# A change to a kernel

A Trainium2 kernel in raw Bass. Each change is traced through the code before it is run; then its result is given, and at the end why.

## The inputs

From the reference program:

~~~python
D_MODEL = 1024
BATCH = 1
SEQ = 128
DEPTH = 2
DEC_BATCH = 1
DEC_SEQ = 512
PAST_LEN = 256
GRID_W = 64
N_MIXERS = 2
N_GLA_LAYERS = (DEPTH + 1) // 2
N_DIFF_LAYERS = DEPTH // 2
GLA_HEADS = 4
GLA_DK = D_MODEL // 2 // GLA_HEADS
GLA_DV = D_MODEL // GLA_HEADS
GLA_HK = GLA_HEADS * GLA_DK
GLA_HV = GLA_HEADS * GLA_DV
GLA_RANK = 16
GLA_TAU = 16.0
GLA_CHUNK = 64
DIFF_HEADS = 8
DIFF_DH = D_MODEL // DIFF_HEADS // 2
DIFF_DV = 2 * DIFF_DH
ROPE_THETA = 10000.0
Q_BLOCK = 128
D_FF = (((8 * D_MODEL + 2) // 3 + 255) // 256) * 256
EPS = 1e-6
kernel_name = 'hybrid_gla_diffattn_diffusion_step'
_drawn_inputs = setup_inputs
def setup_inputs(seed: int = 0) -> dict:
    key = jax.random.key(seed)
    ks = iter(jax.random.split(key, 40))
    f32 = jnp.float32
    def nrm(shape, scale):
        return jax.random.normal(next(ks), shape, f32) * scale
    D = D_MODEL
    NG, ND = N_GLA_LAYERS, N_DIFF_LAYERS
    return {
        'x_prompt': nrm((BATCH, SEQ, D), 1.0),
        'x_sample': nrm((DEC_BATCH, DEC_SEQ, D), 1.0),
        'state_gla_fwd': nrm((DEC_BATCH, NG, GLA_HEADS, GLA_DK, GLA_DV), 1.0),
        'state_gla_bwd': nrm((DEC_BATCH, NG, GLA_HEADS, GLA_DK, GLA_DV), 1.0),
        'cache_diff_k': nrm((DEC_BATCH, ND, PAST_LEN, DIFF_HEADS, 2, DIFF_DH), 1.0),
        'cache_diff_v': nrm((DEC_BATCH, ND, PAST_LEN, DIFF_HEADS, DIFF_DV), 1.0),
        'c': nrm((DEC_BATCH, D), 1.0),
        'c_ctx': nrm((D,), 1.0),
        'w_ada': nrm((DEPTH, D, 6 * D), 0.5 * D ** -0.5),
        'b_ada': nrm((DEPTH, 6 * D), 0.01),
        'g_mix_norm': 1.0 + nrm((DEPTH, D), 0.02),
        'g_ffn_norm': 1.0 + nrm((DEPTH, D), 0.02),
        'w_gla_in': nrm((NG, D, 2 * GLA_HK + 2 * GLA_HV), D ** -0.5),
        'w_gla_g1': nrm((NG, 2, D, GLA_RANK), D ** -0.5),
        'w_gla_g2': nrm((NG, 2, GLA_RANK, GLA_HK), GLA_RANK ** -0.5),
        'b_gla_g': nrm((NG, 2, GLA_HK), 0.1),
        'g_gla_head': 1.0 + nrm((NG, GLA_DV), 0.02),
        'w_gla_out': nrm((NG, GLA_HV, D), GLA_HV ** -0.5),
        'w_diff_qkv': nrm((ND, D, 3 * D), D ** -0.5),
        'lam_q': nrm((ND, 2, DIFF_DH), 0.1),
        'lam_k': nrm((ND, 2, DIFF_DH), 0.1),
        'g_diff_head': 1.0 + nrm((ND, DIFF_DV), 0.02),
        'w_diff_out': nrm((ND, DIFF_HEADS * DIFF_DV, D), (DIFF_HEADS * DIFF_DV) ** -0.5),
        'w_ffn_gate': nrm((DEPTH, D, D_FF), D ** -0.5),
        'w_ffn_up': nrm((DEPTH, D, D_FF), D ** -0.5),
        'w_ffn_down': nrm((DEPTH, D_FF, D), D_FF ** -0.5),
        'g_final': 1.0 + nrm((D,), 0.02),
    }
def setup_inputs(seed=0):
    import zlib
    import numpy as np
    out = dict(_drawn_inputs(seed))
    spreads = {}
    factors = {'state_gla_fwd': 8.0,
     'state_gla_bwd': 8.0,
     'g_ffn_norm': 7.358,
     'g_gla_head': 8.0,
     'lam_k': 7.208,
     'g_diff_head': 64.0,
     'g_final': 7.78,
     'cache_diff_k': 3.278}
    for name, (base, spread) in spreads.items():
        noise = np.random.default_rng([zlib.crc32(name.encode()), seed]).standard_normal(out[name].shape)
        drawn = base * np.exp(spread * noise) if base else spread * noise
        out[name] = __import__('jax').numpy.asarray(drawn.astype(out[name].dtype))
    for name, factor in factors.items():
        out[name] = (out[name] * factor).astype(out[name].dtype)
    return out
~~~

## The kernel

This version passes the check below. Parts that the changes do not touch are left out, as marked.

~~~python
import math
from contextlib import ExitStack
import concourse.bass as bass
from concourse import mybir
F32 = mybir.dt.float32
F32R = mybir.dt.float32r
ALU = mybir.AluOpType
ACT = mybir.ActivationFunctionType
AX_X = mybir.AxisListType.X
P = 128
D = 1024
KD = D // P
# ... lines 13 to 40 left out
def program(nc, x_prompt, x_sample, state_f, state_b, cache_k, cache_v, c, c_ctx, w_ada, b_ada, g_mix, g_ffn,
# ... lines 42 to 44 left out
    with ctx:
# ... lines 46 to 216 left out
        FIRST_STEPS = ["Zf", "Zb", "Af", "VT0", "Tf", "VT1", "Ab", "Tb"]
        STEPS = ["Zf", "Oa", "Ob", "Zb", "OT0", "Af", "OT1", "VT0", "Tf", "VT1", "Ab", "Tb"]
        LAST_STEPS = ["Oa", "Ob", "OT0", "OT1"]
# ... lines 220 to 330 left out
        def _(pool):
# ... lines 332 to 344 left out
            for h in range(GH):
                blocks = ada_blocks_of(h)
                if h == 0:
                    pool.wait_ge(a_first_in[KD - 1], 16)
                ada_block(blocks[0])
# ... lines 350 to 359 left out
                for b in blocks[1:]:
# ... lines 361 to 395 left out
        def _(pe):
# ... lines 397 to 404 left out
            def gemm(pair, slot, kt, hi, lo, gaps={}, arrive=None):
# ... lines 406 to 408 left out
                for k in range(kt):
# ... lines 410 to 414 left out
                    for f in gaps.get(k, ()):
                        f()
            def gemm_both(pair, arrive, gaps={}):
# ... lines 418 to 420 left out
                for k in range(KD):
# ... lines 422 to 426 left out
                    for f in gaps.get(k, ()):
# ... lines 428 to 487 left out
            def gates(h, d, name):
                if not (isinstance(h, int) and h == 0 and d == 0):
                    pe.wait_ge(work_free, step(h, name))
                for s in range(2):
                    mm = pe.matmul(work2[:, s, 0:HALF], g2_head(h, d), z1[:, s * HALF:(s + 1) * HALF],
                                   start=True, stop=True)
                mm.then_inc(work_mm, 1)
            def g2_head(h, d):
                return g2[:, d, h * DK:(h + 1) * DK]
            def five(h, name, pieces):
                pe.wait_ge(work_free, step(h, name))
                for t in range(NT):
                    mm = pe.transpose(work_t[:, t * P:(t + 1) * P], pieces(t), ident[:, :])
                mm.then_inc(work_mm, 1)
            def scores(h, d, name):
                pe.wait_ge(kd_ready, 2 * h + d + 1)
                pe.wait_ge(qd_ready, 2 * h + d + 1)
                pe.wait_ge(work_free, step(h, name))
                for t in range(NT):
                    mm = pe.matmul(work_t[:, t * P:(t + 1) * P], k_d[d][:, t * P:(t + 1) * P],
                                   q_d[d][:, t * P:(t + 1) * P], start=True, stop=True)
                mm.then_inc(work_mm, 1)
            def k_end_turn(h, d, name):
                pe.wait_ge(ke_ready, 2 * h + d + 1)
                five(h, name, lambda t: za[d][:, t * P:(t + 1) * P])
            def v_turn(h, j, name):
                pe.wait_ge(acc_free[j], 3 * h + 2)
                five(h, name, lambda t: v_t[:, t * P:(t + 1) * P])
            def kv_sums(h, d, batch):
                pe.wait_ge(work_free, step(h, ("Tf", "Tb")[d]) + 1)
                pe.wait_ge(work_free, step(h, "VT1") + 1)
                for i in range(2 * batch, min(2 * batch + 2, NDS)):
                    n = (DS_F, DS_B)[d][i]
                    number = 2 * NDS * h + NDS * d + 2 * batch
                    if number:
                        pe.wait_ge(st_upd, number)
                    mm = pe.matmul(spare[:, i % 2, :], k_end[:, n // 2, n % 2, :], v_tok[:, n // 2, :],
                                   start=True, stop=True)
                mm.then_inc(ds_mm, 1)
            def outputs(h, part):
                pe.wait_ge(attn_ready, h)
                pe.wait_ge(st_upd, 2 * NDS * h)
                pe.wait_ge(st_in, 32 * h)
                pe.wait_ge(work_free, step(h, "Oa" if part == 0 else "Ob"))
                for t in (range(4) if part == 0 else (4,)):
                    r = t % 4
                    inter = [(d, cc) for d in range(2) for cc in range(2) if state_in(d, 2 * t + cc) is not None]
                    pe.matmul(work[:, r, :], attn[:, t * P:(t + 1) * P], v_tok[:, t, :], start=True, stop=False,
                              skip_group_check=True)
                    for i, (d, cc) in enumerate(inter):
                        mm = pe.matmul(work[cc * CH:(cc + 1) * CH, r, :],
                                       q_d[d][:, t * P + cc * CH:t * P + (cc + 1) * CH],
                                       state_in(d, 2 * t + cc), start=False, stop=(i == len(inter) - 1),
                                       skip_group_check=True)
                mm.then_inc(work_mm, 1)
            def o_turn(h, j, name):
                pe.wait_ge(o_scaled, h)
                five(h, name, lambda t: o_tok[:, t, j * P:(j + 1) * P])
            pe.wait_ge(g1l, 1)
            pe.wait_ge(lo_ready, 1)
            for k in range(KD):
                pe.wait_ge(h_ready, k + 1)
                head_q = tile_products(0, k, KD, h_hi_k, h_lo_k)
                for n, (w, a) in enumerate(((g1_hi, h_hi), (g1_hi, h_lo), (g1_lo, h_hi))):
                    for s in range(2):
                        mm = pe.matmul(acc[1][0:2 * RANK, s, 0:HALF], w[:, k, :], a[:, k, s * HALF:(s + 1) * HALF],
                                       start=(k == 0 and n == 0), stop=(k == KD - 1 and n == 2))
            head_q.then_inc(unit_mm, 1)
            mm.then_inc(g1_mm, 1)
            pe.wait_ge(z1_ready, 1)
            def gla_head(h):
                first = isinstance(h, int) and h == 0
                def old(f):
                    return [] if first else [f]
# ... lines 562 to 571 stand in the diff
                            f()
# ... lines 573 to 592 stand in the diff
                kv_sums(GH - 1, 1, batch)
                if batch < 4:
                    ada_chunk(ADA_TAIL, batch)
            outputs(GH, 0)
            ada_turn(ADA_TAIL)
            outputs(GH, 1)
            for q in range(4):
                ada_chunk(ADA_TAIL + 1, q)
            o_turn(GH, 0, "OT0")
            o_turn(GH, 1, "OT1")
            ada_turn(ADA_TAIL + 1)
            for q in range(4):
                ada_chunk(ADA_TAIL + 2, q)
            def projection(first, l, extra=()):
                def one(i, peel):
                    def arrive(k):
                        pe.wait_ge(ol_ready, KD * l + k + 1)
                    gemm(first + i, 0, KD, h_hi_k, h_lo_k, {}, arrive if peel else None)
                    gemm(first + i, 1, KD, h_hi_k, h_lo_k, {0: extra} if peel else {})
                one(0, True)
                with pe.Fori(1, KD // 2) as i:
                    one(i, False)
            def ffn(layer, n, beside=None):
                for half in range(2):
                    first = FFN[layer] + half * FHALF
                    if half == 0:
                        gaps = {k: [lambda q=q: ada_chunk(beside, q)] for q, k in enumerate((0, 2, 4, 6))} if beside else {}
                        gemm_both(first, lambda k: pe.wait_ge(h_ready, KD * n + k + 1), gaps)
                        if beside:
                            ada_turn(beside)
                    with pe.Fori(1 - half, HT) as i:
                        gemm(first + i, 0, KD, h_hi_k, h_lo_k)
                        gemm(first + i, 1, KD, h_hi_k, h_lo_k)
                    def down(i, peel):
                        def arrive(k):
                            pe.wait_ge(hidl_ready, HT * (2 * layer + half) + k + 1)
                        for slot in range(2):
                            gemm(first + HT + i, slot, HT, lambda k: hid_hi[:, k, :], lambda k: hid_lo[:, k, :], {},
                                 arrive if peel and slot == 0 else None)
                    down(0, True)
                    with pe.Fori(1, KD // 2) as i:
                        down(i, False)
            def ada_whole(b):
                for q in range(4):
                    ada_chunk(b, q)
                ada_turn(b)
            projection(GLA_OUT, 0, [lambda: ada_turn(ADA_TAIL + 2)])
            sum_squares(1)
            ada_whole(ADA_NORM1)
            ffn(0, 1, ADA_NORM1 + 1)
            sum_squares(2)
            ada_whole(ADA_NORM2)
            def begin(g, name):
                b = buf_of(name)
                if count_of(g, name):
                    pe.wait_ge(buf_free[b], count_of(g, name))
                return bufs[b]
            def split_mul(out, whi, wlo, ahi, alo, start=True, stop=True):
                pe.matmul(out, whi, ahi, start=start, stop=False)
                pe.matmul(out, whi, alo, start=False, stop=False)
                return pe.matmul(out, wlo, ahi, start=False, stop=stop)
            def rotate(g, name, src):
                j = 0 if src is q_f else 1
                pair, slot = dif_unit(g, j)
                out = begin(g, name)
                pe.wait_ge(acc_free[slot], pair + 1)
                if g == 0:
                    pe.wait_ge(dif_in, 16 * 5)
                pe.matmul(out[:, 0:NS], rot[:, :], src[:, 0:NS], start=True, stop=True).then_inc(buf_mm[buf_of(name)], 1)
            def turn(g, name, tiles):
                out = begin(g, name)
                for t, tile in enumerate(tiles):
                    mm = pe.transpose(out[:, t * P:(t + 1) * P], tile, ident[:, :])
                mm.then_inc(buf_mm[buf_of(name)], 1)
            def prepare(g):
                pair, slot = dif_unit(g, 2)
                def v_turn():
                    pe.wait_ge(acc_free[slot], pair + 1)
                    turn(g, "VT", [v_f[:, t * P:(t + 1) * P] for t in range(NT)])
# ... lines 672 to 674 left out
                def ada_rows():
                    out = begin(g, "AD")
                    for q in range(4):
                        mm = ada_chunk(ADA_DIF + g, q, out)
                    mm.then_inc(buf_mm[buf_of("AD")], 1)
# ... lines 680 to 683 left out
                return {0: [lambda: rotate(g, "Rq", q_f)], 1: [lambda: rotate(g, "Rk", k_f)], 2: [ada_rows],
                        3: [v_turn], 4: [k_turn], 5: [lambda: turn(g, "KT", [k_f[:, NS:T]])], 6: [ada_columns]}
# ... lines 686 to 741 left out
            def dif_gemm(h, j, gaps):
# ... lines 743 to 748 left out
                for k in range(KD):
# ... lines 750 to 752 left out
                    for f in gaps.get(k, ()):
# ... lines 754 to 756 left out
            for h in range(1, AH):
                gaps = core(h - 1)
                for j in range(3):
                    dif_gemm(h, j, gaps[j])
            for gaps in core(AH - 1):
                for k in range(KD):
                    for f in gaps.get(k, ()):
# ... lines 764 to 778 left out
        def _(act):
# ... lines 780 to 814 left out
                    act.activation(h_hi[:, k, :], h_f[k % 2][:, :], ACT.Copy).then_inc(hh_ready, 1)
            def ada_rows(b):
                act.wait_ge(ada_mm, 4 * b + 4)
                act.activation(a_row[0:2, :], misc[0:2, :], ACT.Copy).then_inc(ada_row, 1)
            act.wait_ge(vecs_ready, 2)
            act.activation(cond[:, :, 0], vecs[:, C_S:C_S + KD], ACT.Silu)
            act.activation(cond[:, :, 1], vecs[:, C_P:C_P + KD], ACT.Silu).then_inc(cond_ready, 1)
            for k in range(KD):
                act.wait_ge(x_tr, k + 1)
                act.activation(x[:, k, 0:NS], acc[k % 2][:, 0, :], ACT.Copy).then_inc(x_ready, 1)
                act.activation(x[:, k, NS:T], acc[k % 2][:, 1, 0:NP], ACT.Copy).then_inc(x_ready, 1)
                squares(0, k, lambda: act.wait_ge(x_ready, 2 * k + 2))
            norm_inv_sqrt(0, 0)
            split_hi(0, 0)
            act.wait_ge(gla_in_sem, 16 * 6)
            act.activation(g1_hi[:, :, :], g1_raw[:, :, :], ACT.Copy).then_inc(g1h, 1)
            act.wait_ge(ada_mm, 16)
            act.activation(a_first_row[0:2, 0:1024].rearrange("p (b n) -> p b n", b=2), work2[0:2, :, :], ACT.Copy)
            act.activation(a_first_row[0:2, 1024:2048].rearrange("p (b n) -> p b n", b=2), side[0:2, :, :], ACT.Copy)\
                .then_inc(ada_row, 4)
            modulate(0)
            act.wait_ge(zero_set, 2)
            act.wait_ge(g1_mm, 1)
            act.activation(z1[0:2 * RANK, :].rearrange("p (s n) -> p s n", s=2), acc[1][0:2 * RANK, :, 0:HALF],
                           ACT.Copy).then_inc(z1_ready, 1)
            def gate_logs(h, d, name):
                i = 2 * h + d
                act.wait_ge(work_mm, step(h, name) + 1)
                if not (isinstance(h, int) and h == 0):
                    act.wait_ge(work_mm, step(h - 1, ("Tf", "Tb")[d]) + 1)
                act.activation(za[d][:, :].rearrange("p (s n) -> p s n", s=2), work2[:, :, 0:HALF], ACT.Identity,
                               bias=vecs[:, bias_col(h, d)]).then_inc(work_free, 1)
                act.wait_ge(work_free, step(h, name) + 1)
                act.activation(zb[d][:, :], za[d][:, :], ACT.Abs).then_inc(z_step, 1)
                act.wait_ge(z_step, 3 * i + 1)
                act.activation(zb[d][:, :], zb[d][:, :], ACT.Exp, scale=-1.0).then_inc(z_step, 1)
                act.wait_ge(z_step, 3 * i + 2)
                act.activation(zb[d][:, :], zb[d][:, :], ACT.Ln, bias=1.0).then_inc(z_step, 1)
            def bias_col(h, d):
                return slice(B_G + 4 * d + h, B_G + 4 * d + h + 1)
            def decays(h, d):
                i = 2 * h + d
                act.wait_ge(scanned, i + 1)
                act.activation(za[d][:, :], zb[d][:, :], ACT.Exp, scale=1.0 / TAU).then_inc(e_ready, 1)
                act.activation(zb[d][:, :], zb[d][:, :], ACT.Exp, scale=-1.0 / TAU).then_inc(e_ready, 1)
            def read_acc(pair, slot, dst, func, src=None):
                src = acc[slot] if src is None else src
                act.wait_ge(unit_mm, unit(pair, slot) + 1)
                return act.activation(dst.rearrange("p (s n) -> p s n", s=2), src[:, :, 0:HALF], func)\
                    .then_inc(acc_free[slot], 1)
            def k_end_read(h, d, name):
                act.wait_ge(work_mm, step(h, name) + 1)
                if isinstance(h, int) and h == 0 and d == 0:
                    act.wait_ge(zero_set, 3)
                for cc in range(2):
                    rows = slice(cc * CH, (cc + 1) * CH)
                    op = act.activation(k_end[rows, :, cc, :], work_t[rows, :].rearrange("p (t n) -> p t n", t=NT),
                                        ACT.Copy)
                op.then_inc(work_free, 1)
            def o_squares(h, part):
                act.wait_ge(work_free, step(h, "Oa" if part == 0 else "Ob") + 1)
                for t in (range(4) if part == 0 else (4,)):
                    if NT * (h - 1) + t:
                        act.wait_ge(o_sq, NT * (h - 1) + t)
                    act.activation(sq_dump[:, :], o_tok[:, t, :], ACT.Square, accum_out=small[:, t:t + 1])\
                        .then_inc(o_sq, 1)
            def o_rstd(h):
                act.wait_ge(on_step, 4 * (h - 1) + 1)
                act.activation(small[:, 16:16 + NT], small[:, 8:8 + NT], ACT.Ln).then_inc(on_act, 1)
                act.wait_ge(on_act, 2 * (h - 1) + 1)
                act.activation(small[:, 16:16 + NT], small[:, 16:16 + NT], ACT.Exp, scale=-0.5).then_inc(on_act, 1)
            def gla_head(h):
                first = isinstance(h, int) and h == 0
# ... lines 888 to 901 stand in the diff
                ada_rows(blocks[0])
                gate_logs(h, 1, "Zb")
                split_hi(p + 1, 1)
                read_acc(p, 1, k_t[:, :], ACT.Copy)
                decays(h, 0)
                split_hi(p + 2, 0)
                if not first:
                    act.wait_ge(work_mm, step(h - 1, "VT1") + 1)
# ... lines 910 to 921 stand in the diff
                read_acc(p + 2, 1, r_s[:, 1, :], ACT.Silu)
                k_end_read(h, 1, "Tb")
            for h in range(GH):
                gla_head(h)
            ada_rows(ADA_TAIL)
            o_squares(GH, 0)
            o_squares(GH, 1)
            o_rstd(GH)
            ada_rows(ADA_TAIL + 1)
            def split_o(l, last_unit, tile_ready):
                act.wait_ge(unit_mm, last_unit)
                for k in range(KD):
                    tile_ready(k)
                    act.activation(h_hi[:, k, :], o_buf[:, k, :], ACT.Copy).then_inc(oh_ready, 1)
            split_o(0, unit(GLA_OUT, 0), lambda k: act.wait_ge(work_free, step(GH, "OT1") + 1))
            def projection(first, n, after):
                def one(i, last):
                    split_hi(first + i, 1)
                    if last:
                        after()
                    else:
                        split_hi(first + i + 1, 0)
                for i in range(KD // 2):
                    one(i, i == KD // 2 - 1)
                    for s in range(2):
                        k = 2 * i + s
                        squares(n, k, lambda: act.wait_ge(acc_free[s], first + i + 1))
                split_hi(first + KD // 2, 1)
            def ffn(layer, n, last_split, beside=None):
                for half in range(2):
                    first = FFN[layer] + half * FHALF
                    done = HT * (2 * layer + half)
                    def up(i, last, split_1=True):
                        if split_1:
                            split_hi(first + i, 1)
                        split_hi(first + i + 1, 0, HT if last else KD)
                        act.wait_ge(unit_mm, unit(first + i, 0) + 1)
                        act.wait_ge(acc_free[1], first + i)
                        act.activation(silu_g[:, :].rearrange("p (s n) -> p s n", s=2), acc[0][:, :, 0:HALF],
                                       ACT.Silu).then_inc(acc_free[0], 1)
                        act.wait_ge(acc_free[1], first + i + 1)
                        act.activation(hid_hi[:, bass.ds(i, 1), :].rearrange("p a n -> p (a n)"), hid_f[:, :],
                                       ACT.Copy).then_inc(hidh_ready, 1)
                    if half == 0:
                        if beside:
                            ada_rows(beside)
                        up(0, False, False)
                        with act.Fori(1, HT - 1) as i:
                            up(i, False)
                    else:
                        with act.Fori(0, HT - 1) as i:
                            up(i, False)
                    up(HT - 1, True)
                    def down(i, last):
                        split_hi(first + HT + i, 1, HT)
                        if last:
                            if half == 0:
                                split_hi(first + HT + i + 1, 0)
                            else:
                                last_split()
                        else:
                            split_hi(first + HT + i + 1, 0, HT)
                    for i in range(KD // 2):
                        down(i, i == KD // 2 - 1)
                        if half == 1:
                            for s in range(2):
                                k = 2 * i + s
                                squares(n + 1, k, lambda: act.wait_ge(acc_free[s], first + HT + i + 1))
                if layer == 0:
                    split_hi(DIF_IN, 1)
            ada_rows(ADA_TAIL + 2)
            projection(GLA_OUT, 1, lambda: split_hi(FFN[0], 0))
            norm_inv_sqrt(1, 1)
            ada_rows(ADA_NORM1)
# ... lines 996 to 998 left out
            ada_rows(ADA_NORM2)
# ... lines 1000 to 1130 left out
        def _(dve):
            def split_lo(pair, slot, kt=KD):
                dve.wait_ge(hi_ready, unit(pair, slot) + 1)
                dve.tensor_tensor(w_lo[slot][:, 0:kt * P], w_raw[slot][:, 0:kt * P],
                                  w_hi[slot][:, 0:kt * P].bitcast(F32), ALU.subtract).then_inc(lo_ready, 1)
# ... lines 1136 to 1153 left out
            def mods_ready(blocks):
                if blocks <= ADA_DIF:
                    dve.wait_ge(ada_mod, blocks)
                else:
                    g = blocks - 1 - ADA_DIF
# ... lines 1159 to 1179 left out
            def ada_mods(b):
                dve.wait_ge(ada_t, b + 1)
                dst = mods[:, 4 * b:4 * b + 4, :] if isinstance(b, int) else mods[:, bass.ds(4 * b, 4), :]
                bias = mod_bias[:, 4 * b:4 * b + 4] if isinstance(b, int) else mod_bias[:, bass.ds(4 * b, 4)]
                dve.tensor_tensor(dst, misc[:, 0:8].rearrange("p (j v) -> p j v", v=2),
                                  bias.unsqueeze(2).to_broadcast([P, 4, 2]), ALU.add).then_inc(ada_mod, 1)
# ... lines 1186 to 1193 left out
            split_lo(0, 0)
# ... lines 1195 to 1210 left out
            def decayed(h, d):
                i = 2 * h + d
                dve.wait_ge(e_ready, 2 * i + 2)
                dve.wait_ge(acc_free[0], 3 * h + 1)
                dve.wait_ge(acc_free[1], 3 * h + 1)
                if not (isinstance(h, int) and h == 0):
                    dve.wait_ge(work_mm, step(h, "Ob") + 1)
                dve.scalar_tensor_tensor(out=q_d[d][:, :], in0=q_t[:, :], scalar=DK ** -0.5, in1=za[d][:, :],
                                         op0=ALU.mult, op1=ALU.mult).then_inc(qd_ready, 1)
                dve.tensor_tensor(k_d[d][:, :], k_t[:, :], zb[d][:, :], ALU.mult).then_inc(kd_ready, 1)
                last = za[d][:, :].rearrange("p (n c) -> p n c", c=CH)[:, :, CH - 1 if d == 0 else 0]
                dve.tensor_copy(decay[:, d, :], last).then_inc(dec_ready, 1)
                dve.wait_ge(dec_ready, i + 1)
                dve.wait_ge(kd_ready, i + 1)
                dve.tensor_tensor(za[d][:, :].rearrange("p (n c) -> p n c", c=CH),
                                  k_d[d][:, :].rearrange("p (n c) -> p n c", c=CH),
                                  decay[:, d, :].unsqueeze(2).to_broadcast([P, NCH, CH]), ALU.mult)\
                    .then_inc(ke_ready, 1)
            def masked(h, d, name):
                dve.wait_ge(work_mm, step(h, name) + 1)
                if h == 0 and d == 0:
                    dve.wait_ge(gla_in_sem, 16 * 6)
                dst = attn if d == 0 else zb[1]
                dve.tensor_tensor(dst[:, :].rearrange("p (t n) -> p t n", t=NT),
                                  work_t.rearrange("p (t n) -> p t n", t=NT),
                                  mask[:, d, :].unsqueeze(1).to_broadcast([P, NT, P]), ALU.mult)\
                    .then_inc(work_free, 1)
                if d == 0:
                    return
                dve.wait_ge(work_free, step(h, name) + 1)
                dve.tensor_tensor(attn[:, :], attn[:, :], zb[1][:, :], ALU.add).then_inc(attn_ready, 1)
            def v_read(h, j, name):
                dve.wait_ge(work_mm, step(h, name) + 1)
                dve.tensor_copy(v_tok[:, :, j * P:(j + 1) * P], work_t.rearrange("p (t n) -> p t n", t=NT))\
                    .then_inc(work_free, 1)
            def states(h, d):
                if h >= 1:
                    dve.wait_ge(st_out[d], 16 * h)
                dve.wait_ge(st_in, 32 * (h + 1))
                for i, n in enumerate((DS_F, DS_B)[d]):
                    number = 2 * NDS * h + NDS * d + i
                    dve.wait_ge(ds_mm, (NDS + 1) * h + (NDS + 1) // 2 * d + i // 2 + 1)
                    before = state_in(d, n)
                    if before is None:
                        dve.tensor_copy(state_out(d, n), spare[:, i % 2, :]).then_inc(st_upd, 1)
                    else:
                        if number:
                            dve.wait_ge(st_upd, number)
                        dve.scalar_tensor_tensor(out=state_out(d, n), in0=before, scalar=decay[:, d, n:n + 1],
                                                 in1=spare[:, i % 2, :], op0=ALU.mult, op1=ALU.add)\
                            .then_inc(st_upd, 1)
            def o_copy(h, part):
                dve.wait_ge(work_mm, step(h, "Oa" if part == 0 else "Ob") + 1)
                for t in (range(4) if part == 0 else (4,)):
                    op = dve.tensor_copy(o_tok[:, t, :], work[:, t % 4, :])
                op.then_inc(work_free, 1)
            def o_norm(h):
                g = h - 1
                v, y, t = small[:, 8:8 + NT], small[:, 16:16 + NT], small[:, 24:24 + NT]
                dve.wait_ge(o_sq, NT * h)
                dve.tensor_scalar(v, small[:, 0:NT], 1.0 / DV, EPS, ALU.mult, ALU.add).then_inc(on_step, 1)
                dve.wait_ge(on_act, 2 * g + 2)
                dve.scalar_tensor_tensor(out=t, in0=y, scalar=-0.5, in1=y, op0=ALU.mult, op1=ALU.mult)\
                    .then_inc(on_step, 1)
                dve.wait_ge(on_step, 4 * g + 2)
                dve.tensor_tensor(t, t, v, ALU.mult).then_inc(on_step, 1)
                dve.wait_ge(on_step, 4 * g + 3)
                dve.scalar_tensor_tensor(out=y, in0=t, scalar=1.5, in1=y, op0=ALU.add, op1=ALU.mult)\
                    .then_inc(on_step, 1)
                dve.wait_ge(on_step, 4 * g + 4)
                for tt in range(NT):
                    op = dve.tensor_scalar(o_tok[:, tt, :], o_tok[:, tt, :], small[:, 16 + tt:17 + tt], None, ALU.mult)
                op.then_inc(o_scaled, 1)
            def o_gate(h, j, name):
                g = h - 1
                dve.wait_ge(work_mm, step(h, name) + 1)
                dve.wait_ge(acc_free[0], 3 * h)
                dve.wait_ge(acc_free[1], 3 * h)
                dve.scalar_tensor_tensor(out=o_buf[:, 2 * g + j, :], in0=work_t, scalar=vecs[:, G_GH + j:G_GH + j + 1],
                                         in1=r_s[:, j, :], op0=ALU.mult, op1=ALU.mult).then_inc(work_free, 1)
            def gla_head(h):
                p = 3 * h
                first = h == 0
                split_lo(p, 1)
# ... lines 1295 to 1310 stand in the diff
                split_lo(p + 2, 0)
                masked(h, 0, "Af")
                if not first:
# ... lines 1314 to 1326 stand in the diff
            o_copy(GH, 0)
            ada_mods(ADA_TAIL)
            o_copy(GH, 1)
            o_norm(GH)
            o_gate(GH, 0, "OT0")
            o_gate(GH, 1, "OT1")
            ada_mods(ADA_TAIL + 1)
            def split_o(l):
                for k in range(KD):
                    dve.wait_ge(oh_ready, KD * l + k + 1)
                    dve.tensor_tensor(h_lo[:, k, :], o_buf[:, k, :], h_hi[:, k, :].bitcast(F32), ALU.subtract)\
                        .then_inc(ol_ready, 1)
            split_o(0)
            def add_to_x(pair, slot, k, part):
                dve.wait_ge(unit_mm, unit(pair, slot) + 1)
                g = part * 8 + k
                one = bass.ds(g, 1) if not isinstance(g, int) else slice(g, g + 1)
                xk = x[:, k, :] if isinstance(k, int) else x[:, bass.ds(k, 1), :].rearrange("p a n -> p (a n)")
                for half, lo, hi, v in ((0, 0, HALF, 0), (1, HALF, NS, 0), (1, NS, T, 1)):
                    op = dve.scalar_tensor_tensor(out=xk[:, lo:hi],
                                                  in0=acc[slot][:, half, lo - half * HALF:hi - half * HALF],
                                                  scalar=mods[:, one, v], in1=xk[:, lo:hi],
                                                  op0=ALU.mult, op1=ALU.add)
                op.then_inc(acc_free[slot], 1)
            def projection(first, l, n, after, beside=None):
                mods_ready(AB * l + 6)
                for i in range(KD // 2):
                    split_lo(first + i, 1)
                    if i < KD // 2 - 1:
                        split_lo(first + i + 1, 0)
                    else:
                        after()
                    for s in range(2):
                        add_to_x(first + i, s, 2 * i + s, l * 6 + 2)
                        if 2 * i + s:
                            add_squares(n, 2 * i + s)
                    if beside and i == 0:
                        ada_mods(beside)
                split_lo(first + KD // 2, 1)
            def ffn(layer, n, last_split, beside=None):
                for half in range(2):
                    first = FFN[layer] + half * FHALF
                    done = HT * (2 * layer + half)
                    def up(i, last, split_1=True):
                        if split_1:
                            split_lo(first + i, 1)
                        split_lo(first + i + 1, 0, HT if last else KD)
                        dve.wait_ge(acc_free[0], first + i + 1)
                        dve.wait_ge(unit_mm, unit(first + i, 1) + 1)
                        dve.tensor_tensor(hid_f[:, :].rearrange("p (s n) -> p s n", s=2),
                                          silu_g[:, :].rearrange("p (s n) -> p s n", s=2), acc[1][:, :, 0:HALF],
                                          ALU.mult).then_inc(acc_free[1], 1)
                        dve.wait_ge(acc_free[1], first + i + 1)
                        dve.wait_ge(hidh_ready, done + i + 1)
                        dst = hid_lo[:, bass.ds(i, 1), :].rearrange("p a n -> p (a n)")
                        up_part = hid_hi[:, bass.ds(i, 1), :].rearrange("p a n -> p (a n)").bitcast(F32)
                        dve.tensor_tensor(dst, hid_f[:, :], up_part, ALU.subtract).then_inc(hidl_ready, 1)
                    if half == 0:
                        up(0, False, False)
                        if beside:
                            ada_mods(beside)
                    with dve.Fori(1 - half, HT - 1) as i:
                        up(i, False)
                    up(HT - 1, True)
                    if half == 0:
                        mods_ready(AB * layer + 12)
                    for i in range(KD // 2):
                        split_lo(first + HT + i, 1, HT)
                        if i < KD // 2 - 1:
                            split_lo(first + HT + i + 1, 0, HT)
                        elif half == 0:
                            split_lo(first + HT + i + 1, 0)
                        else:
# ... lines 1400 to 1404 left out
                if layer == 0:
                    split_lo(DIF_IN, 1)
            projection(GLA_OUT, 0, 1, lambda: split_lo(FFN[0], 0), ADA_TAIL + 2)
            variance(1, var[:, :])
            newton_step(1, var[:, :], rstd[:, :], sq[0][:, :])
            ada_mods(ADA_NORM1)
            gains(1)
            modulate(1, 1)
            ffn(0, 1, lambda: split_lo(DIF_IN, 0), ADA_NORM1 + 1)
            variance(2, var[:, :])
            newton_step(2, var[:, :], rstd[:, :], sq[0][:, :])
            ada_mods(ADA_NORM2)
# ... lines 1417 to 1529 left out
            def next_split(h, j):
                u = 3 * h + j + 1
                split_lo(DIF_IN + u // 2, u % 2)
# ... lines 1533 to 1575 left out
            projection(DIF_OUT, 1, 3, lambda: split_lo(FFN[1], 0))
# ... lines 1577 to 1626 left out
~~~

## The check

Each version is built for the chip and then run in the instruction-level simulator with its race detector on. The run must end, and the outputs must be finite and agree with the reference within bounds. A version can fail by a data race, a semaphore race, a deadlock, NaN or inf, wrong values, a read of memory that it has not written, or a refusal by the build. The simulator fills memory that was never written with NaN and refuses most reads of bytes that still belong to an earlier tile. The race detector takes semaphore waits and drains, with what follows from them, as order. Queue order serves between TensorE's matmuls and transposes, except in the row-tile case below; on another engine it does not order a compute instruction's write after an earlier compute instruction's read, whatever the distance. It also counts as data races, when nothing orders them, two engines on one PSUM bank and 32-partition quadrant, reads included; two matmuls from different row tiles of one tiling mode into one bank and quadrant; and two Pool instructions in which different Q7 cores both read or both write the same 16 partitions, the cores being counted from each operand's start partition. A wait on an engine's compute instruction covers its earlier compute instructions. Most reads of SBUF or PSUM bytes last written under another tensor's name are refused, padding included.

## Change 1, to the kernel above

~~~diff
--- before.py
+++ after.py
@@ -562,10 +562,9 @@
                 blocks = ada_blocks_of(h)
                 ada = [[lambda q=q, b=b: ada_chunk(b, q) if b else None for q in range(4)] for b in (blocks + [None])[:2]]
                 turns = [lambda b=b: ada_turn(b) if b else None for b in (blocks + [None])[:2]]
-                gaps = {0: old(lambda: kv_sums(h - 1, 1, 0)), 1: old(lambda: kv_sums(h - 1, 1, 1)),
-                        2: old(lambda: kv_sums(h - 1, 1, 2)),
-                        3: [lambda: gates(h, 0, "Zf")] + old(lambda: kv_sums(h - 1, 1, 3)),
-                        4: old(lambda: kv_sums(h - 1, 1, 4)), 5: [ada[0][0]], 7: old(lambda: outputs(h, 0)) + [ada[0][1]]}
+                gaps = {0: old(lambda: kv_sums(h - 1, 1, 0)), 1: [ada[0][0]], 2: old(lambda: kv_sums(h - 1, 1, 1)),
+                        3: [lambda: gates(h, 0, "Zf")], 4: old(lambda: kv_sums(h - 1, 1, 2)), 5: [ada[0][1]],
+                        6: old(lambda: kv_sums(h - 1, 1, 3)), 7: [ada[0][2]]}
                 if first:
                     for k in range(KD):
                         for f in gaps.get(k, ()):
@@ -573,20 +572,20 @@
                 else:
                     gemm(3 * h, 0, KD, h_hi_k, h_lo_k, gaps)
                 gemm(3 * h, 1, KD, h_hi_k, h_lo_k,
-                     {3: old(lambda: outputs(h, 1)) + [ada[0][2]], 5: [ada[0][3]], 7: [lambda: gates(h, 1, "Zb")]})
+                     {0: old(lambda: kv_sums(h - 1, 1, 4)), 1: [ada[0][3]], 2: old(lambda: outputs(h, 0)),
+                      4: old(lambda: outputs(h, 1)), 6: [turns[0]], 7: [lambda: gates(h, 1, "Zb")]})
                 gemm(3 * h + 1, 0, KD, h_hi_k, h_lo_k,
-                     {3: [turns[0]], 7: old(lambda: o_turn(h, 0, "OT0"))})
+                     {1: [ada[1][0]], 5: [ada[1][1]], 7: old(lambda: o_turn(h, 0, "OT0"))})
                 gemm(3 * h + 1, 1, KD, h_hi_k, h_lo_k,
-                     {1: [ada[1][0]], 3: [lambda: scores(h, 0, "Af")], 5: [ada[1][1]],
+                     {1: [ada[1][2]], 3: [lambda: scores(h, 0, "Af")], 5: [ada[1][3]],
                       7: old(lambda: o_turn(h, 1, "OT1"))})
                 gemm(3 * h + 2, 0, KD, h_hi_k, h_lo_k,
-                     {1: [lambda: v_turn(h, 0, "VT0")], 3: [ada[1][2]],
-                      4: [lambda: k_end_turn(h, 0, "Tf")], 6: [ada[1][3]]})
+                     {0: [turns[1]], 1: [lambda: v_turn(h, 0, "VT0")], 4: [lambda: k_end_turn(h, 0, "Tf")],
+                      7: [lambda: v_turn(h, 1, "VT1")]})
                 gemm(3 * h + 2, 1, KD, h_hi_k, h_lo_k,
-                     {0: [lambda: v_turn(h, 1, "VT1")], 2: [lambda: kv_sums(h, 0, 0)], 3: [lambda: kv_sums(h, 0, 1)],
-                      4: [lambda: scores(h, 1, "Ab"), lambda: kv_sums(h, 0, 2)],
-                      5: [lambda: kv_sums(h, 0, 3)], 6: [turns[1], lambda: kv_sums(h, 0, 4)],
-                      7: [lambda: k_end_turn(h, 1, "Tb")]})
+                     {1: [lambda: kv_sums(h, 0, 0)], 2: [lambda: scores(h, 1, "Ab")], 3: [lambda: kv_sums(h, 0, 1)],
+                      5: [lambda: kv_sums(h, 0, 2)],
+                      6: [lambda: kv_sums(h, 0, 3)], 7: [lambda: kv_sums(h, 0, 4), lambda: k_end_turn(h, 1, "Tb")]})
             for h in range(GH):
                 gla_head(h)
             for batch in range((NDS + 1) // 2):
@@ -888,14 +887,13 @@
                 p = 3 * h
                 split_hi(p, 1)
                 gate_logs(h, 0, "Zf")
-                if not first:
-                    o_squares(h, 0)
                 split_hi(p + 1, 0)
                 if not first:
                     act.wait_ge(qd_ready, 2 * h)
                     act.wait_ge(kd_ready, 2 * h)
                 read_acc(p, 0, q_t[:, :], ACT.Copy)
                 if not first:
+                    o_squares(h, 0)
                     o_squares(h, 1)
                     o_rstd(h)
                 blocks = ada_blocks_of(h)
@@ -910,12 +908,12 @@
                 read_acc(p + 1, 0, v_t[:, :], ACT.Copy)
                 decays(h, 1)
                 split_hi(p + 2, 1)
+                for b in blocks[1:]:
+                    ada_rows(b)
                 act.wait_ge(work_mm, step(h, "VT0") + 1)
                 read_acc(p + 1, 1, v_t[:, :], ACT.Copy)
                 k_end_read(h, 0, "Tf")
                 split_hi(p + 3, 0)
-                for b in blocks[1:]:
-                    ada_rows(b)
                 if not first:
                     act.wait_ge(work_free, step(h, "OT1") + 1)
                 read_acc(p + 2, 0, r_s[:, 0, :], ACT.Silu)
@@ -1295,16 +1293,15 @@
                 if not first:
                     states(h - 1, 1)
                 log_decay(h, 0)
+                split_lo(p + 1, 0)
                 if not first:
                     o_copy(h, 0)
-                split_lo(p + 1, 0)
-                if not first:
                     o_copy(h, 1)
                     o_norm(h)
                 split_lo(p + 1, 1)
-                decayed(h, 0)
                 blocks = ada_blocks_of(h)
                 ada_mods(blocks[0])
+                decayed(h, 0)
                 log_decay(h, 1)
                 if not first:
                     o_gate(h, 0, "OT0")
@@ -1314,13 +1311,13 @@
                     o_gate(h, 1, "OT1")
                 decayed(h, 1)
                 split_lo(p + 2, 1)
+                for b in blocks[1:]:
+                    ada_mods(b)
                 v_read(h, 0, "VT0")
                 split_lo(p + 3, 0)
                 v_read(h, 1, "VT1")
                 states(h, 0)
                 masked(h, 1, "Ab")
-                for b in blocks[1:]:
-                    ada_mods(b)
             for h in range(GH):
                 gla_head(h)
             states(GH - 1, 1)
~~~

### Trace

1. Hunks in order.
 - PE slot-0 gaps: `kv_sums(h-1,1,·)` spread to k=0,2,4,6; ada chunks 0, 1, 2 at k=1,5,7; `outputs(h,0)` leaves (`spare`, `misc`, `work`; `ds_mm`, `ada_mm`).
 - PE later gemms: batch 4, chunk 3, both outputs and `turns[0]` go into unit (3h,1). The second block's chunks go into pair 3h+1, `turns[1]` into (3h+2,0) k=0, and VT1 into (3h+2,0) k=7. The d=0 sums are respaced.
 - ACT: `o_squares(h,0)` moves behind `read_acc(p,0)`; `ada_rows(blocks[1:])` moves ahead of the VT0 wait.
 - DVE: `split_lo(p+1,0)` moves ahead of `o_copy(h,0)`; `ada_mods(blocks[0])` ahead of `decayed(h,0)`; `ada_mods(blocks[1:])` ahead of `v_read(h,0,"VT0")`.

2. Does the order of uses of `work` still match the step lists? For h≥1 PE issues Zf (slot 0 k=3), Oa, Ob, Zb (slot 1 k=2,4,7), OT0 (3h+1 slot 0 k=7), Af, OT1 (slot 1 k=3,7), VT0, Tf, VT1 (3h+2 slot 0 k=1,4,7), Ab, Tb (slot 1 k=2,7). That is `STEPS` exactly. For h=0 the O and OT entries drop, giving Zf, Zb, Af, VT0, Tf, VT1, Ab, Tb, which is `FIRST_STEPS`. The `work_free` and `work_mm` counts therefore still name the intended step.

3. Counts of `ds_mm`: the loop `range((NDS + 1) // 2)` and `(NDS + 1) * h` fit five batches per direction with NDS=9. In head 1 the d=1 batches of head 0 come at k=0,2,4,6 and slot 1 k=0; batch 4 waits `st_upd` 9+8=17. DVE's `states(0,1)` waits `ds_mm` 6 to 10 in turn. Batch order on PE is unchanged, so each value still means the same batch.

4. Does DVE stuck in `states(h-1,1)` starve PE before batch 4? PE must finish (3h,0) and start (3h,1). The lo weights of (3h,1) come from `split_lo(p, 1)`, which stands before `states(h - 1, 1)`. Gates Zf at k=3 waits only for Tb's read, done on ACT. The printed waits form no circle here.

5. Outputs of head 1: Oa at (3,1) k=2 waits `st_upd` 18. All ten sums (both directions, batch 4 included) are issued by k=0, and `states(0,0)` and `states(0,1)` drain them. Oa also needs Zf read by ACT's `gate_logs`. Ob at k=4 waits for `o_copy(h, 0)` on DVE. Now `split_lo(p+1,0)` precedes it and waits `hi_ready` of (4,0). ACT issues `split_hi(p + 1, 0)` right after `gate_logs`, now without `o_squares(h,0)` ahead of it. Had that square remained ahead, ACT would wait for Oa's copy while DVE waited for ACT; the ACT hunk removes precisely that edge. The body of `split_hi` is left out; its natural free condition is unit (3,0), finished before Oa.

6. ACT then runs `read_acc(p,0)`, squares 0 and 1, and `o_rstd`. These need Oa and Ob copied and `o_norm`'s first op. DVE's `o_norm` waits `o_sq` 5 and then `on_act` 2. Each side supplies the other's next value, so the pair advances. `o_tok` is rewritten by the scaling only after `on_act`, which covers ACT's earlier reads.

7. `turns[0]` at (3h,1) k=6: does it wait on something behind it? It needs ACT's `ada_rows(blocks[0])`, which waits `ada_mm` 4b+4; chunk 3 was issued at k=1. ACT gets there after `o_rstd`, whose inputs are Ob at k=4. Gates Zb at k=7 wait for Ob's copy. ACT does not need Zb before `ada_rows`. The line order `ada_rows(blocks[0])` then `gate_logs(h, 1, "Zb")` closes this.

8. The second block's chunk 0 at (3h+1,0) k=1 must not overwrite `misc` before DVE reads the turn. The body of `ada_chunk` is left out, so its wait cannot be quoted. DVE reaches `ada_mods(blocks[0])` after `split_lo(p+1,1)`, whose hi half ACT produces after Zb and, presumably, after (3h,1). Both precede this chunk. If the chunk waits for `ada_mod`, as its reuse of `misc` needs, that value arrives; the old place of `ada_mods`, behind `decayed(h,0)`, would only have been later.

9. OT0, Af and OT1: Af needs `decayed(h,0)` and the OT0 read. DVE runs `decayed(h,0)`, `log_decay(h,1)`, `o_gate` OT0, `split_lo(p+2,0)`, `masked` Af. ACT's `decays(h,0)` and `split_hi(p+2,0)` depend on units (3h,1) and (3h+1,0), both finished before Af. OT1 at k=7 follows the mask. No circle in the printed waits.

10. Second `ada_rows` on ACT: after `split_hi(p+2,1)` it needs chunk 3, issued at (3h+1,1) k=5. `turns[1]` at (3h+2,0) k=0 then needs that row. DVE waits at `ada_mods(blocks[1])` for the turn before `v_read` VT0; PE issues the turn before VT0. The order agrees on all three engines.

11. VT1 at (3h+2,0) k=7 waits `acc_free[1]` 3h+2 and Tf's read. ACT does `read_acc(p+1,1)` after the VT0 matmul wait, then `k_end_read` Tf, both before `split_hi(p+3,0)`. VT1's issue does not depend on DVE's later `split_lo(p+3,0)`. The write of `v_t` for half 1 follows VT0, and VT1 follows that write through `acc_free[1]`.

12. WAR checks. `k_end` for Tf is written after `work_mm` of Tf, and the sums that read the old contents stand before Tf on PE; MATMULs complete in program order by the Trainium skill's TensorE page. Tb likewise follows batch 4, since k=7 lists the sum first. `v_tok` is rewritten after VT0, behind both outputs and the last d=1 sum. `q_d` keeps `dve.wait_ge(work_mm, step(h, "Ob") + 1)`. `attn` is rewritten after the Af matmul, behind outputs.

13. Banks: does `spare` see two engines at once? `number` makes each batch wait for every earlier state update, and DVE waits for its batch. Ab at k=2 and the sums use different tensors. The skill's first-write clearing does no harm, since every sum is a one-matmul group.

14. End of head: `states(h,0)` precedes `masked` Ab, and needs batches up to (3h+2,1) k=7. Batch 4 comes before the Tb turn, which alone waits for Ab's mask. Between k=2 and k=7 PE waits only on `st_upd`, supplied by DVE. The order closes.

15. First trip h=0: the gaps run without a gemm: chunk 0, gates Zf, chunks 1 and 2. `work2` was copied to `a_first_row` by ACT before `z1_ready`, on which PE waits. One-block heads get None entries that do nothing.

16. The Pool body is partly left out. Chunk 0 of head h now stands ahead of sums 1 to 4 of head h-1; had Pool to wait for those states before `ada_block(blocks[0])`, a circle would exist. The printed lines show no such wait, so this stays a residual risk and not a finding.

17. Weighing: the riskiest new order is `split_lo(p+1,0)` ahead of `o_copy(h,0)`, closed by moving `o_squares(h,0)` behind `split_hi(p + 1, 0)`. The producer moves match the consumer moves on all three engines. A pass is forecast, with a hang through the unseen Pool or DMA waits the main alternative.

Verdict before the run: it passes the check (chance of passing: 72 in 100).

### Result

The version passed the check.

## Why change 1 passed

A near version deadlocked:

~~~text
DeadlockException: Deadlock detected!
simulate(): machine quiescent with 17 timeline(s) still parked — deadlock:
  Core 0: PE waits for ACT, ACT waits for PE.
  The program has branches, so an instruction said to be still to come may never run.
  Core 0: PE is stuck at I-1431 (Matmult, kernel.py:500): work_free (Sem155) is 6 and must be >= 7. ACT I-8317 (Activation, kernel.py:870) would add 1, but comes 1 instruction after I-8316, where ACT is stuck; 41 more instructions would add to it.
[cut]
~~~

From that version to this one:

~~~diff
--- before.py
+++ after.py
@@ -586,5 +586,5 @@
                      {1: [lambda: kv_sums(h, 0, 0)], 2: [lambda: scores(h, 1, "Ab")], 3: [lambda: kv_sums(h, 0, 1)],
                       5: [lambda: kv_sums(h, 0, 2)],
-                      6: [lambda: kv_sums(h, 0, 3)], 7: [lambda: k_end_turn(h, 1, "Tb"), lambda: kv_sums(h, 0, 4)]})
+                      6: [lambda: kv_sums(h, 0, 3)], 7: [lambda: kv_sums(h, 0, 4), lambda: k_end_turn(h, 1, "Tb")]})
             for h in range(GH):
                 gla_head(h)
@@ -888,6 +888,4 @@
                 split_hi(p, 1)
                 gate_logs(h, 0, "Zf")
-                if not first:
-                    o_squares(h, 0)
                 split_hi(p + 1, 0)
                 if not first:
@@ -896,4 +894,5 @@
                 read_acc(p, 0, q_t[:, :], ACT.Copy)
                 if not first:
+                    o_squares(h, 0)
                     o_squares(h, 1)
                     o_rstd(h)
@@ -1295,8 +1294,7 @@
                     states(h - 1, 1)
                 log_decay(h, 0)
+                split_lo(p + 1, 0)
                 if not first:
                     o_copy(h, 0)
-                split_lo(p + 1, 0)
-                if not first:
                     o_copy(h, 1)
                     o_norm(h)
~~~

The order that could most easily have broken is the last gap of unit (3h+2, 1): `7: [lambda: kv_sums(h, 0, 4), lambda: k_end_turn(h, 1, "Tb")]`. On the DVE, `states(h, 0)` stands before `masked(h, 1, "Ab")` and waits for `ds_mm` from all five batches. Tb waits for Ab's read, so the sum must precede it on the PE.

The near version listed Tb first. In head 0, Tb has index 7 in `FIRST_STEPS`, and the message shows `work_free` at 6 where 7 is needed: six reads are done and Ab's is missing. The DVE would supply it from `masked`, but there `states` waits for the fifth `ds_mm`, which batch 4 gives and which stands behind Tb. The message does not name the DVE. It names ACT's I-8317 as an adder; likely that is Tb's `k_end_read`, whose I-8316 waits for the very Tb that is stuck, so ACT is a victim. The DVE link is read from the code.

The deciding rule comes from the code: a wait must not stand on its queue ahead of an instruction that leads to its own increment.

On a chip. No chip run of this version is shown, and a pass in the simulator leaves that open.

The trace in hindsight. The forecast was right. Step 14 decided it: batch 4 before Tb, with `states(h,0)` ahead of Ab's mask.

False step: 14, "Between k=2 and k=7 PE waits only on `st_upd`". Each later `kv_sums` also waits on `work_free` for Tf and VT1, and Tb waits on `ke_ready`; the `work_free` values were already met by batch 0 at k=1, so the conclusion stands.

Step 17 ranked another place as riskiest, which the message does not exercise. Steps 5, 8, 9 and 16 rested on left-out bodies; the pass settles their doubt about a hang, under the check only.

To carry over. When matmul batches and transposes are respaced on the PE queue, check at each gap with two entries whether the first waits for a read that another engine makes only after it has consumed the second's result.
